# A change to a kernel

A Trainium2 kernel in raw Bass. Each change is traced through the code before it is run; then its result is given, and at the end why.

## The inputs

From the reference program:

~~~python
D_MODEL = 1024
BATCH = 1
SEQ = 256
DEPTH = 2
CHUNK = 64
EPS = 1e-6
GM_WIDTH = 1024
GM_GROUPS = 4
GM_BLOCK = 128
MLA_HEADS = 8
MLA_NOPE = 128
MLA_ROPE = 64
MLA_VDIM = 128
MLA_QK_DIM = MLA_NOPE + MLA_ROPE
MLA_Q_RANK = 384
MLA_KV_RANK = 256
MLA_WIDTH = MLA_HEADS * MLA_VDIM
ROPE_THETA = 10000.0
Q_BLOCK = 128
LRU_WIDTH = 1280
LRU_BLOCKS = 16
LRU_BW = LRU_WIDTH // LRU_BLOCKS
LRU_C = 8.0
CONV_W = 4
IN_SIZES = (GM_WIDTH, GM_WIDTH, GM_WIDTH, MLA_Q_RANK, MLA_KV_RANK, MLA_ROPE, MLA_WIDTH,
            LRU_WIDTH, LRU_WIDTH, D_MODEL, D_MODEL, D_MODEL)
N_IN = sum(IN_SIZES)
N_A = DEPTH // 2
N_B = DEPTH - N_A
POOL_WINDOWS = (2, 4, 8, 16)
POOL_GROUP = D_MODEL // len(POOL_WINDOWS)
N_HEADS = 16
HEAD_DIM = 64
N_KV_GROUPS = 4
HEADS_PER_GROUP = N_HEADS // N_KV_GROUPS
CMP_STRIDE = 16
CMP_LEN = 2 * CMP_STRIDE
CMP_HIDDEN = 128
SLC_BLOCK = 64
N_SELECT = 16
WINDOW = 512
Q_BLOCK_2 = 64
N_BRANCH = 3
ROPE_THETA_2 = 500000.0
ROT_DIM = HEAD_DIM // 4
D_FF = 2816
def setup_inputs(seed=0):
    out = dict(first_inputs(seed))
    for name, value in second_inputs(seed + 1).items():
        if name != "x":
            out[name + "_2"] = value
    return out
def setup_inputs(seed=0):
    import zlib
    import numpy as np
    out = dict(_drawn_inputs(seed))
    spreads = {}
    factors = {'gm_ln_g': 4.464,
     'gm_ln_b': 4.127,
     'gm_bs': 3.979,
     'mla_q_norm_g': 8.0,
     'mla_kv_norm_g': 8.0,
     'lru_b_a': 42.332,
     'lru_b_x': 24.612,
     'norm_kv_2': 8.0,
     'cmp_pos_k_2': 8.0,
     'cmp_pos_v_2': 4.129,
     'ffn_conv_b_2': 4.882,
     'norm_ple_2': 8.0}
    for name, (base, spread) in spreads.items():
        noise = np.random.default_rng([zlib.crc32(name.encode()), seed]).standard_normal(out[name].shape)
        drawn = base * np.exp(spread * noise) if base else spread * noise
        out[name] = __import__('jax').numpy.asarray(drawn.astype(out[name].dtype))
    for name, factor in factors.items():
        out[name] = (out[name] * factor).astype(out[name].dtype)
    return out
~~~

## The kernel

This version passes the check below. Parts that the changes do not touch are left out, as marked.

~~~python
import math
from collections import defaultdict
from contextlib import ExitStack
import numpy as np
import concourse.bass as bass
from concourse import mybir
F32 = mybir.dt.float32
F32R = mybir.dt.float32r
I32 = mybir.dt.int32
ACT = mybir.ActivationFunctionType
ALU = mybir.AluOpType
AX = mybir.AxisListType
P = 128
D = 1024
TOK = 256
TT = TOK // P
KT = D // P
# ... lines 18 to 20 left out
GM_GROUPS = 4
QR, KVR, ROPE, NOPE, VD, HEADS = 384, 256, 64, 128, 128, 8
QKD = NOPE + ROPE
LRU = 1280
LT = LRU // P
# ... lines 26 to 42 left out
FT = FF // P
# ... lines 44 to 131 left out
LAYER_ROWS = (("pre", KT), ("post", KT), ("qn", 3), ("kvn", 2), ("cw", CONV1 * LT), ("cb", LT),
              ("ba", LT), ("bx", LT), ("lam", LT))
# ... lines 134 to 152 left out
    def given(self, key, k=1):
        self.n[key] += k
        return k
    def taken(self, key, k=1):
        self.n[key] += k
        return self.n[key]
    def bank(self, ring, j=0):
        return (self.n[ring] + j) % 4 + (0 if ring == "J" else 4)
    def turn(self, ring, j=0):
        return (self.n[ring] + j) // 4 + 1
    def go(self, key, k):
        self.n[key] += k
def program(nc, slots, ins, out):
    ctx = ExitStack()
    with ctx:
# ... lines 168 to 177 left out
        def kb(n):
            return (None, [P, 256 * n], F32)
# ... lines 180 to 185 left out
        w_hi = [sb(f"w_hi{b}", [P, PIECE], F32R) for b in range(RING)]
        landing = overlay([(f"raw{b}", [P, PIECE], F32) for b in range(RING)])
        raw = [landing[f"raw{b}"] for b in range(RING)]
        w_lo = [sb(f"w_lo{b}", [P, PIECE], F32R) for b in range(RING)]
        rs = sb("rs", [P, TOK])
        cell = sb("cell", [P, 1])
        sink = sb("sink", [P, 1])
        hf = sb("hf", [P, 2, TOK])
        decay = sb("decay", [P, L, LT])
        dt1 = sb("dt1", [P, 4, L, LT])
        sm = sb("sm", [P, 4, 16])
        ln = sb("ln", [P, 8])
        o = overlay(
            [("R", [P, LT, TOK], F32), ("I", [P, LT, TOK], F32),
             ("cqv", [P, 5, TOK], F32), ("c_hi", [P, 5, TOK], F32R), ("c_lo", [P, 5, TOK], F32R),
             ("wg", [P, 2, 2, len(PAIRS), P], F32), ("kr", [P, TOK], F32), kb(1),
             ("q", [P, HEADS, TOK], F32), ("qr", [P, 4, TOK], F32), ("kn", [P, HEADS, TOK], F32),
             ("vm", [P, TT, HEADS * VD], F32), ("krz", [P, 2, TOK], F32), ("xc", [P, LT, TOK], F32),
             ("zc", [P, LT, TOK], F32)],
            [kb(20), ("S1", [P, HEADS, TOK], F32), ("S0", [P, HEADS, P], F32), ("p0T", [P, HEADS, P], F32),
             ("p1T", [P, 2, 4, P], F32), ("zb", [P, HEADS, TOK], F32),
             ("yb_hi", [P, KT, TOK], F32R), ("yb_lo", [P, KT, TOK], F32R),
             ("vT", [P, TT, GM], F32), ("lng", [P, GM], F32), ("lnb", [P, GM], F32),
             ("uz", [P, KT, TOK], F32), ("rec", [P, 1, TOK], F32), kb(4), ("yc_hi", [P, LT, TOK], F32R), ("yc_lo", [P, LT, TOK], F32R)],
            [kb(20), ("G", [P, KT, TOK], F32), ("ya_hi", [P, KT, TOK], F32R), ("ya_lo", [P, KT, TOK], F32R)],
            [kb(20), ("ws", [P, GM_GROUPS, P], F32), ("wsT", [P, GM_GROUPS, P], F32),
             ("bs", [P, GM_GROUPS, P], F32)],
            [kb(20), ("tok_in", [P, TT, D], F32), ("rows", [P, 7, P], F32)],
            [kb(20), (None, [P, KT, TOK], F32),
             ("hp", [P, KT, 8 + TOK], F32), ("ha", [P, KT, 8 + TOK], F32), ("hb", [P, KT, 8 + TOK], F32),
             ("hu", [P, KT, TOK], F32)],
            [(None, [P, 9, TOK], F32), ("p_hi", [P, L * 2, TOK], F32R), ("p_lo", [P, L * 2, TOK], F32R), kb(3),
             (None, [P, KT, TOK], F32),
             ("y2_hi", [P, FT, TOK], F32R), ("y2_lo", [P, FT, TOK], F32R), ("ua", [P, 2, TOK], F32),
             ("ug", [P, 2, TOK], F32), ("sg", [P, 2, TOK], F32)],
            [("p_in", [P, L, TT, 256], F32), ("pf", [P, L * 2, TOK], F32)],
            [("cos2", [P, TOK], F32), ("sin2", [P, TOK], F32), ("vsw", [P, TT, 2, 256], F32), ("gt", [P, TT, 48], F32),
             ("nm", [P, 2, 16], F32), ("sums", [P, 2, 16], F32), ("rg", [P, 2, 16], F32), ("cm", [P, 32], F32),
             ("pb", [P, 2], F32), ("kcz", [P, 2, NG, 16], F32)],
            [kb(17), ("ident_r", [P, P], F32R), ("causal_r", [P, P], F32R), ("rtmp", [P, 2, TOK], F32),
             ("om", [P, 2, TT, 256], F32), ("otmp", [P, 2, 256], F32), ("Tc", [P, TT, NH, 16], F32)],
            [kb(28), ("q2", [P, KT, TOK], F32), ("kr2", [P, 4, TOK], F32), ("kz", [P, 2, 4, 2, TOK], F32),
             ("h2_hi", [P, KT, TOK], F32R), ("h2_lo", [P, KT, TOK], F32R), ("gtT", [P, TOK], F32), ("tcT", [P, NG, TOK], F32),
             kb(1), ("w1", [P, 2, 16, P], F32), ("cc", [P, 2, 4, TOK], F32), ("w2", [P, 2, P], F32), ("ge", [P, 4, 60], F32),
             ("kcd", [P, 64], F32), ("posi", [P, TOK], I32), ("ang", [P, 4, TOK], F32), ("vcz", [P, NG, 256], F32)],
            [kb(56), ("t1T", [P, 4, 4, P], F32), ("t0T", [P, 4, 2, P], F32)],
            [kb(78), ("T1", [P, 2, 4, 2, TOK], F32), ("T0", [P, 2, 4, 2, P], F32)],
            [kb(102), (None, [P, 816], F32), ("TcP", [P, TT, NH, 32], F32)],
        )
        ps = [ctx.enter_context(nc.psum_tensor(f"bank{b}", [P, 512], F32)) for b in range(8)]
        sems = {n: ctx.enter_context(nc.semaphore(n)) for n in (
            [f"raw_full{b}" for b in range(RING)] + ["hi_done", "w_split", "w_begun"]
            + [f"full{b}" for b in range(8)] + [f"free{b}" for b in range(8)]
            + ["const_in", "x_in", "rows_zero", "rows_in", "par_ready", "x_ready", "sq", "mean_sq", "rstd", "hf_ready",
               "h_hi_done", "h_ready", "act_part", "dve_step", "act_step", "conv_ready", "cq_raw", "cq_f", "c_hi_done",
               "c_ready", "ms_c", "rstd_c", "kr_raw", "kr_ready", "qr_raw", "q_ready", "kv_ready", "gate_zero",
               "gate_in", "gate_used", "attn_dead", "s_ready", "p_exp", "p_ready", "pT_ready", "zb_ready", "y_f",
               "y_hi_done", "y_ready", "yc_f", "yc_hi_done", "yc_ready", "ln_sq", "ln_rstd", "m_hi_done", "v_ready", "ln_in", "ws_in", "wsT_ready", "vn_ready", "u_dead", "ln_part",
# ... lines 244 to 248 left out
        full, free = ([sems[f"{k}{b}"] for b in range(8)] for k in ("full", "free"))
        c = {k: cst[:, a:b] for k, (a, b) in CONST.items()}
        R, I, cqv, c_hi, c_lo, wg = o["R"], o["I"], o["cqv"], o["c_hi"], o["c_lo"], o["wg"]
        q, qr, kn, vm, kr, krz, xc, zc = o["q"], o["qr"], o["kn"], o["vm"], o["kr"], o["krz"], o["xc"], o["zc"]
        S1, S0, p0T, p1T, zb, yb_hi, yb_lo = (o[k] for k in ("S1", "S0", "p0T", "p1T", "zb", "yb_hi", "yb_lo"))
        vT, lng, lnb, uz, yc_hi, yc_lo = (o[k] for k in ("vT", "lng", "lnb", "uz", "yc_hi", "yc_lo"))
        rec = o["rec"]
        G, ya_hi, ya_lo, ws, wsT, bs = (o[k] for k in ("G", "ya_hi", "ya_lo", "ws", "wsT", "bs"))
# ... lines 257 to 276 left out
        def _(sp):
# ... lines 278 to 302 left out
            for l in range(L):
# ... lines 304 to 316 left out
                def square(label, t, c0):
                    for i in range(2):
                        for j in range(2):
                            load(j, rows_of(t, l, 0, KT, i * 2 * SW + (c0 + j * SW), SW))
                        w.go("S", 2)
                square("zb", w_in, COL_ZB)
                square("v", w_in, COL_V)
# ... lines 324 to 327 left out
                square("ga", w_in, COL_GA)
                square("a", ins["w_proj_a"], 0)
                square("gb", w_in, COL_GB)
                square("b", ins["w_proj_b"], 0)
                square("gc", w_in, COL_GC)
# ... lines 333 to 336 left out
                square("out", ins["w_out"], 0)
# ... lines 338 to 379 left out
        def _(pool):
# ... lines 381 to 415 left out
            for l in range(L):
# ... lines 417 to 429 left out
                pool.dma_start(ws[:, :, :], ins["gm_ws"][bass.ds(l, 1)].rearrange("a g i j -> i (a g) j"))\
                    .then_inc(sems["ws_in"], 16)
                pool.dma_start(bs[:, :, :].rearrange("p g j -> p (g j)"),
# ... lines 433 to 449 left out
        def _(pe):
# ... lines 451 to 465 left out
            def features(j, job, cols, act, k0=0, start=True, stop=True, ready=None, tiles=KT,
                         only=(0, 1), last_use=True, width=P):
                slot = w.n["S"] + j
                k_tiles, n = SLOTS[slot]
                hi, lo = act
                banks = [w.bank("J", job + t) for t in range(len(cols))]
                if start:
                    for t, bank in enumerate(banks):
                        pe.wait_ge(free[bank], w.turn("J", job + t))
                parts = [(half, k, ka) for half, (ka, kb) in enumerate(halves(k_tiles)) if half in only
                         for k in range(ka, kb)]
                for half, k, ka in parts:
                    if k == ka:
                        b = half_ready(slot, half)
                    if ready:
                        pe.wait_ge(sems[ready], w.value(ready, k0 + k + 1 - tiles))
                    for t, col in enumerate(cols):
                        mm = three(ps[banks[t]][0:width, 0:TOK], col(w_hi[b], k - ka, n), col(w_lo[b], k - ka, n),
                                   hi[:, k0 + k, :], lo[:, k0 + k, :],
                                   start and k == parts[0][1], stop and k == parts[-1][1],
                                   last_use and k == ka and t == 0)
                        if k == parts[-1][1] and stop:
                            mm.then_inc(sems[f"full{banks[t]}"], 1)
            def queries(j, job):
                slot = w.n["S"] + j
                for half, n in ((0, 2), (1, 1)):
# ... lines 492 to 495 left out
                    for k in range(3):
                        for t, bank in enumerate(banks):
                            at = (k * n + t) * P
                            mm = three(acc(bank), w_hi[b][:, at:at + P], w_lo[b][:, at:at + P],
                                       c_hi[:, k, :], c_lo[:, k, :], k == 0, k == 2, k == 0 and t == 0)
                            if k == 2:
                                mm.then_inc(sems[f"full{bank}"], 1)
            def tokens(j, job, act):
# ... lines 504 to 508 left out
                for half, (ka, kb) in enumerate(halves(k_tiles)):
                    b = half_ready(slot, half)
                    for k in range(ka, kb):
# ... lines 512 to 537 left out
            def keys_values(j, job, act):
                slot = w.n["S"] + j
                bs_ = [half_ready(slot, half) for half in range(2)]
                hi, lo = ([t[b][:, :].rearrange("p (h n) -> p h n", h=4) for b in bs_] for t in (w_hi, w_lo))
                for t in range(4):
                    bank = w.bank("J", job + t)
                    pe.wait_ge(free[bank], w.turn("J", job + t))
                    for k in range(2):
                        mm = three(acc(bank), hi[k][:, t, 0:NOPE], lo[k][:, t, 0:NOPE],
                                   act[0][:, k, :], act[1][:, k, :], k == 0, k == 1)
                    mm.then_inc(sems[f"full{bank}"], 1)
                for t in range(TT):
                    bank = w.bank("J", job + 4 + t)
                    pe.wait_ge(free[bank], w.turn("J", job + 4 + t))
                    for k in range(2):
                        mm = three(ps[bank][:, :], act[0][:, k, t * P:(t + 1) * P], act[1][:, k, t * P:(t + 1) * P],
                                   hi[k][:, :, NOPE:2 * P], lo[k][:, :, NOPE:2 * P], k == 0, k == 1, t == TT - 1)
                    mm.then_inc(sems[f"full{bank}"], 1)
            h = (h_hi, h_lo)
            TWO = [plain(0), plain(P)]
# ... lines 558 to 564 left out
            for l in range(L):
                norm_sum(G, KT, 2)
                w.go("h_ready", KT)
                for i in range(5):
                    features(0, 0, TWO, h, ready="h_ready")
                    features(1, 2, TWO, h)
                    w.go("S", 2), w.go("J", 4)
                features(0, 0, TWO, h)
                features(1, 2, [plain(0)], h)
                features(2, 3, TWO, h)
                features(3, 5, [plain(0, 64)], h, width=64)
                for job, t0, n in ((6, 0, 3), (7, 3, 2)):
                    b = w.bank("J", job)
                    pe.wait_ge(free[b], w.turn("J", job))
                    pe.wait_ge(sems["cq_raw"], w.taken("cq_raw", n))
                    for t in range(n):
                        mm = pe.matmul(acc(b), c["ones"], m[:, t0 + t, :], start=(t == 0), stop=(t == n - 1))
                    mm.then_inc(sems[f"full{b}"], 1)
                pe.wait_ge(sems["conv_ready"], w.taken("conv_ready", LT))
                pe.wait_ge(sems["gate_in"], w.taken("gate_in", 16 * 2 * len(gate_pieces())))
                for t in range(LT):
                    rep, o_ = t // 5, t % 5
                    near = [(n, i_) for n, (oo, i_) in enumerate(PAIRS) if oo == o_]
                    for g in range(2):
                        b = side()
                        for n, (pair, i_) in enumerate(near):
                            mm = pe.matmul(acc(b), wg[:, g, rep, pair, :], xc[:, 5 * rep + i_, :],
                                           start=(n == 0), stop=(n == len(near) - 1))
                        filled(mm, b)
                b = side()
                pe.wait_ge(free[w.bank("J", 5)], w.turn("J", 5) + 1)
                filled(pe.matmul(acc(b), c["swap1"], kr[:, :], start=True, stop=True), b)
                w.go("S", 4), w.go("J", 8)
# ... lines 598 to 611 stand in the diff
                    pe.wait_ge(free[w.bank("J", -j)], w.turn("J", -j) + 1)
                for j in range(4):
                    b = side()
                    for n in range(2):
                        hd = 2 * j + n
                        pe.matmul(ps[b][:, n * TOK:(n + 1) * TOK], q[:, hd, P:TOK], kn[:, hd, :], start=True, stop=False)
                        mm = pe.matmul(ps[b][:, n * TOK:(n + 1) * TOK], qr[:, j, P:TOK],
                                       krz[:, n, :], start=False, stop=True)
                    filled(mm, b)
                for j in range(2):
                    b = side()
                    for n in range(4):
                        hd = 4 * j + n
                        pe.matmul(ps[b][:, n * P:(n + 1) * P], q[:, hd, 0:P], kn[:, hd, 0:P], start=True, stop=False)
                        mm = pe.matmul(ps[b][:, n * P:(n + 1) * P], qr[:, hd // 2, 0:P],
                                       krz[:, hd % 2, 0:P], start=False, stop=True)
                    filled(mm, b)
                def square(label, act, ready=None):
                    for i in range(2):
                        for j in range(2):
                            features(j, 2 * j, TWO, act, ready=None if j else ready)
                        w.go("S", 2), w.go("J", 4)
                square("zb", h)
# ... lines 635 to 649 left out
                                           start=(k == 0), stop=(k == TT - 1))
                        filled(mm, b)
                turn_pair(0)
                turn_pair(1)
                pe.wait_ge(free[w.bank("K", -3)], w.turn("K", -3) + 1)
                pe.wait_ge(free[w.bank("K", -4)], w.turn("K", -4) + 1)
                pv(0, 2)
                turn_pair(2)
                pv(1, 4)
                turn_pair(3)
                pv(2, 4)
                pv(3, 3)
                pe.drain().then_inc(sems["attn_dead"], w.given("attn_dead"))
                for i in range(2):
                    for j in range(2):
                        tokens(j, 2 * j, h)
                    w.go("S", 2), w.go("J", 4)
                pe.wait_ge(sems["ws_in"], w.taken("ws_in", 32))
                transposes([ws[:, g, :] for g in range(GM_GROUPS)])
                for i in range(4):
# ... lines 670 to 675 stand in the diff
                    b = side()
                    for n in range(TT):
# ... lines 678 to 684 stand in the diff
                square("b", (yb_hi, yb_lo))
                pe.drain().then_inc(sems["b_used"], w.given("b_used"))
                square("gc", h)
                w.go("yc_ready", LT)
                for i in range(2):
                    for j in range(2):
                        ready = None if j else "yc_ready"
                        features(2 * j, 2 * j, TWO, (yc_hi, yc_lo), stop=False, ready=ready, tiles=LT)
                        features(2 * j + 1, 2 * j, TWO, (yc_hi, yc_lo), k0=5, start=False, ready=ready, tiles=LT)
                    w.go("S", 4), w.go("J", 4)
                w.go("m_ready", KT)
                square("out", h, "m_ready")
                norm_sum(G, KT, KT)
            w.go("f_ready", 2)
            norm_sum(G, KT, 2)
            pe.wait_ge(sems["p_in_done"], 16)
            for l in range(L):
                transposes([p_in[:, l, t, f * P:(f + 1) * P] for f in range(2) for t in range(TT)])
            pe.wait_ge(sems["u_ready"], w.taken("u_ready", KT))
            def pooled(g):
# ... lines 705 to 717 left out
            def ffn(l):
                norm_sum(G, KT, 4 if l else 2)
                w.go("h_ready", KT)
                for i in range(FT // 2):
                    features(0, 0, TWO, h, ready="h_ready")
                    features(1, 2, TWO, h)
                    w.go("S", 2), w.go("J", 4)
                w.go("f_ready", FT)
                for i in range(2):
                    for j in range(2):
                        for k, n in enumerate((8, 8, 6)):
                            features(3 * j + k, 2 * j, TWO, (y2_hi, y2_lo), k0=8 * k, start=k == 0, stop=k == 2,
                                     ready=None if j else "f_ready", tiles=FT)
# ... lines 731 to 733 left out
                for n in range(2):
                    features(0, 4 * n, [plain((4 * n + t) * P) for t in range(4)],
# ... lines 736 to 738 left out
                square("ple", h, "h_ready")
# ... lines 740 to 757 left out
            for j in range(4):
                features(j, 2 * j, TWO, h, ready=None if j else "h_ready")
# ... lines 760 to 777 left out
            features(0, 0, [plain(0, 48)], h2, width=48)
# ... lines 779 to 788 left out
            def query(g):
                features(g, 2 * g, TWO, h2)
# ... lines 791 to 923 left out
        def _(act):
            w = Walk(act, "act")
            def hi(j, half, ahead=2):
                slot = w.n["S"] + j + ahead
                if slot < len(SLOTS):
                    piece, b, size = piece_of(slot, half)
                    act.wait_ge(sems[f"raw_full{b}"], landed(piece))
                    act.copy(w_hi[b][:, 0:size], raw[b][:, 0:size]).then_inc(sems["hi_done"], 1)
# ... lines 932 to 942 left out
            def norm(src, squares_ready=False):
# ... lines 944 to 949 left out
                act.activation(rs[:, :], rs[:, :], ACT.Sqrt).then_inc(sems["rstd"], w.given("rstd"))
            def split_h():
                for t in range(KT):
                    act.wait_ge(sems["hf_ready"], w.taken("hf_ready"))
                    act.copy(h_hi[:, t, :], hf[:, t % 2, :]).then_inc(sems["h_hi_done"], w.given("h_hi_done"))
            act.wait_ge(sems["const_in"], 16)
            act.copy(sink[:, :], c["ones"][:, 0:1])
# ... lines 957 to 963 left out
            def root(i, tile0):
                t = dyn(i, 1, tile0)
                act.wait_ge(sems["sqrt_ask"], w.taken("sqrt_ask"))
                act.activation(R[:, t, :], R[:, t, :], ACT.Sqrt).then_inc(sems["sqrt_done"], w.given("sqrt_done"))
            def high_yc(i, tile0):
                t = dyn(i, 1, tile0)
                act.wait_ge(sems["yc_f"], w.taken("yc_f"))
                act.copy(yc_hi[:, t, :], R[:, t, :]).then_inc(sems["yc_hi_done"], w.given("yc_hi_done"))
            for l in range(L):
# ... lines 973 to 975 left out
                for i in range(5):
                    for n in range(2):
                        hi(0, n)
                        first_of("J", n, xc[:, dyn(i, 2, n), :], ACT.Identity,
                                 bias=par[:, bass.ds(l * P + (i * 2 + (ROW["cb"] + n)), 1)],
                                 scale=par[:, bass.ds(l * P + (i * 2 + (ROW["cw"] + 3 * LT + n)), 1)])
                    for n in range(2):
                        hi(1, n)
                        first_of("J", 2 + n, zc[:, dyn(i, 2, n), :], ACT.Sigmoid)
                    w.go("S", 2), w.go("J", 4)
                job = 0
                for j, nt in enumerate((2, 1, 2)):
                    for n in range(2):
                        hi(j, n)
                    for n in range(nt):
                        b = w.bank("J", job)
                        act.wait_ge(full[b], w.turn("J", job))
                        act.activation(m[:, job, :], acc(b), ACT.Square).then_inc(sems["cq_raw"], w.given("cq_raw"))
                        evac("J", job, cqv[:, job, :])
                        job += 1
                hi(3, 0)
                hi(3, 1)
                b = w.bank("J", 5)
# ... lines 999 to 1010 stand in the diff
                        ins_ = act.activation(dst[:, t, :], acc(b), ACT.Sigmoid, bias=vec(l, name, t))
                        ins_.then_inc(free[w.bank("K", 2 * t + g)], 1)
                    act.wait_ge(free[w.bank("K", 2 * t)], w.turn("K", 2 * t) + 1)
                    act.activation(R[:, t, :], R[:, t, :], ACT.Tanh,
                                          scale=decay[:, bass.ds(l, 1), t])\
                                              .then_inc(sems["tanh_ready"], w.given("tanh_ready"))
                w.go("K", 20 + 1 + 4)
                w.go("S", 4), w.go("J", 8)
                for j in range(4):
                    hi(j, 0)
                    evac("J", 3 * j, q[:, 2 * j, :])
                    evac("J", 3 * j + 1, q[:, 2 * j + 1, :])
                    hi(j, 1)
                    evac("J", 3 * j + 2, qr[:, j, :])
                w.go("S", 4), w.go("J", 12)
                for j in range(2):
                    for n in range(4):
                        evac("J", 6 * j + n, kn[:, 4 * j + n, :])
                    hi(j, 0)
                    hi(j, 1)
# ... lines 1031 to 1053 left out
                def y_tile(k, t, hi_part):
                    act.wait_ge(free[w.bank("K", k)], w.turn("K", k) + 1)
                    act.copy(hi_part[:, t, :], hf[:, t % 2, :]).then_inc(sems["y_hi_done"], w.given("y_hi_done"))
# ... lines 1057 to 1066 left out
                    for j in range(2):
                        hi(j, 0)
                        evac("J", 2 * j, vT[:, 0, bass.ds(i * 512 + j * SW, SW)])
                        hi(j, 1)
                        evac("J", 2 * j + 1, vT[:, 1, bass.ds(i * 512 + j * SW, SW)])
                    w.go("S", 2), w.go("J", 4)
                mf = m[:, :, :].rearrange("p (a b) n -> p a (b n)", a=2)
                act.wait_ge(sems["ln_part"], w.taken("ln_part"))
                for t in range(TT):
                    ins_ = act.activation(mf[:, t, :], vT[:, t, :], ACT.Square, accum_out=ln[:, 4 + t:5 + t])
                ins_.then_inc(sems["ln_sq"], w.given("ln_sq"))
                act.wait_ge(sems["ln_part"], w.taken("ln_part"))
                act.activation(ln[:, 6:8], ln[:, 6:8], ACT.Sqrt).then_inc(sems["ln_rstd"], w.given("ln_rstd"))
                w.go("K", 1)
                for i in range(4):
                    for n in range(2):
                        hi(0, n)
                        evac("J", n, uz[:, dyn(i, 2, n), :])
                    root(i, 0)
                    for n in range(2):
                        hi(1, n)
# ... lines 1088 to 1099 stand in the diff
                                evac("J", 2 * j + n, G[:, dyn(i, 4, 2 * j + n), :], ACT.Sigmoid)
                            if j == 0 and tile0 is not None:
                                root(i, tile0)
                        if tile0 is not None:
                            high_yc(i, tile0)
                        w.go("S", 2), w.go("J", 4)
                def idle(label, tile0=None):
                    for i in range(2):
                        for j in range(2):
                            for n in range(2):
                                hi(j, n)
                            if j == 0 and tile0 is not None:
                                root(i, tile0)
                        if tile0 is not None:
                            high_yc(i, tile0)
                        w.go("S", 2), w.go("J", 4)
                def evacuated_all():
                    for j in range(1, 5):
                        act.wait_ge(free[w.bank("J", -j)], w.turn("J", -j) + 1)
                gate("ga", 4)
                idle("a", 6)
# ... lines 1121 to 1125 left out
                for i in range(2):
                    for j in range(2):
# ... lines 1128 to 1131 left out
                        for n in range(2):
                            act.wait_ge(sems["m_f"], w.taken("m_f"))
                            t = dyn(i, 4, 2 * j + n)
                            act.copy(h_hi[:, t, :], m[:, t, :]).then_inc(sems["m_hi_done"], w.given("m_hi_done"))
# ... lines 1136 to 1153 left out
            for t in range(KT):
                act.wait_ge(sems["u_f"], w.taken("u_f"))
                act.copy(h_hi[:, t, :], hu[:, t, :]).then_inc(sems["u_hi_done"], w.given("u_hi_done"))
            for l in range(L):
                act.wait_ge(sems["pf_ready"], w.taken("pf_ready"))
                for f in range(2):
                    ins_ = act.copy(p_hi[:, 2 * l + f, :], pf[:, 2 * l + f, :])
# ... lines 1161 to 1170 left out
            def ffn(l):
# ... lines 1172 to 1174 left out
                for i in range(FT // 2):
# ... lines 1176 to 1187 left out
                    for n in range(2):
                        act.wait_ge(sems["f_f"], w.taken("f_f"))
                        act.copy(y2_hi[:, dyn(i, 2, n), :], ua[:, n:n + 1, :])\
# ... lines 1191 to 1223 left out
            act.copy(ident_r[:, :], c["ident"])
            act.copy(causal_r[:, :], c["causal1"][:, P:TOK]).then_inc(sems["masks_r"], 1)
            def split_h2(tiles):
                for t in tiles:
                    act.wait_ge(sems["hf_ready"], w.taken("hf_ready"))
                    act.copy(h2_hi[:, t, :], hf[:, t % 2, :]).then_inc(sems["h_hi_done"], w.given("h_hi_done"))
# ... lines 1230 to 1290 left out
            def high_o(g):
                b = w.bank("K", at(f"C{g}"))
                act.wait_ge(full[b], w.turn("K", at(f"C{g}")))
                act.copy(h_hi[:, 2 * g:2 * g + 2, :].rearrange("p a n -> p (a n)"), ps[b][:, :])\
# ... lines 1295 to 1330 left out
        def _(dve):
# ... lines 1332 to 1351 left out
                recip_mean(rs[:, :], acc(b), n, "K").then_inc(sems["mean_sq"], w.given("mean_sq"))
# ... lines 1353 to 1357 left out
            def h_tiles(src, gain, low=None, ready="h_ready", high=None, tiles=range(KT)):
                low, high = low or h_lo, high or h_hi
                def full(t):
                    dve.scalar_tensor_tensor(hf[:, t % 2, :], src[:, t, :], gain(t), rs[:, :],
# ... lines 1362 to 1364 left out
                for t in tiles:
                    if t + 1 in tiles:
                        if t > tiles[0]:
                            dve.wait_ge(sems[ready], w.value(ready))
                        full(t + 1)
                    dve.wait_ge(sems["h_hi_done"], w.taken("h_hi_done"))
                    dve.tensor_tensor(low[:, t, :], hf[:, t % 2, :], high[:, t, :].bitcast(F32),
                                      ALU.subtract).then_inc(sems[ready], w.given(ready))
# ... lines 1373 to 1386 left out
                dve.tensor_copy(par[:, 2 * u * P:2 * u * P + n], ps[b][:, 0:n]).then_inc(free[w.bank("K", 4 + u)], 1)
                dve.wait_ge(free[w.bank("K", 4 + u)], w.turn("K", 4 + u) + 1)
            w.go("K", 8)
            lam = par[:, 0:2 * P].rearrange("p (l n) -> p l n", l=2)[:, :, ROW["lam"]:ROW["lam"] + LT]
# ... lines 1391 to 1423 left out
            def begin(t):
                dve.wait_ge(sems["tanh_ready"], w.taken("tanh_ready"))
                dve.tensor_tensor(xc[:, t, :], xc[:, t, :], I[:, t, :], ALU.mult)
                ins_ = dve.tensor_scalar(rec[:, :, :], R[:, t, :], 1.0, None, ALU.add)
# ... lines 1428 to 1430 left out
                dve.reciprocal(rec[:, :, :], rec[:, :, :]).then_inc(sems["dve_step"], w.given("dve_step"))
                dve.wait_ge(sems["dve_step"], w.value("dve_step"))
            def finish(t):
                dve.wait_ge(sems["sqrt_done"], w.taken("sqrt_done"))
                dve.scalar_tensor_tensor(R[:, t, :], R[:, t, :], 2.0, rec[:, :, :], ALU.mult, ALU.mult)\
# ... lines 1436 to 1438 left out
                dve.tensor_scalar(I[:, t, :], rec[:, :, :], 2.0, -1.0, ALU.mult, ALU.add)\
# ... lines 1440 to 1448 left out
            def last(t):
                dve.wait_ge(sems["yc_hi_done"], w.taken("yc_hi_done"))
                dve.tensor_tensor(yc_lo[:, t, :], R[:, t, :], yc_hi[:, t, :].bitcast(F32), ALU.subtract)\
                    .then_inc(sems["yc_ready"], w.given("yc_ready"))
            for l in range(L):
                norm_h(x, lambda t: vec(l, "pre", t))
                for i in range(5):
                    for n in range(2):
                        lo(0, n)
                    for n in range(2):
# ... lines 1459 to 1461 left out
                        for d in range(1, CONV1):
                            ins_ = dve.scalar_tensor_tensor(
                                xc[:, t, d:TOK], ps[b][:, 0:TOK - d].rearrange("p (a n) -> p a n", a=1),
                                par[:, bass.ds(l * P + (i * 2 + (ROW["cw"] + (3 - d) * LT + n)), 1)],
# ... lines 1466 to 1479 left out
                dve.drain().then_inc(sems["conv_ready"], LT)
                for j in range(4):
                    lo(j, 0), lo(j, 1)
                for k, n in enumerate((QR, KVR)):
                    b = w.bank("J", 6 + k)
                    dve.wait_ge(full[b], w.turn("J", 6 + k))
                    ins_ = recip_mean(hf[:, k, :], acc(b), n, "J", 6 + k)
                ins_.then_inc(sems["ms_c"], w.given("ms_c"))
                dve.wait_ge(sems["rstd_c"], w.taken("rstd_c"))
                for t in range(5):
                    dve.scalar_tensor_tensor(cqv[:, t, :], cqv[:, t, :],
                                                    vec(l, "qn", t) if t < 3 else vec(l, "kvn", t - 3),
                                                    hf[:, t // 3, :], ALU.mult, ALU.mult)\
                                                        .then_inc(sems["cq_f"], w.given("cq_f"))
                for t in range(5):
                    dve.wait_ge(sems["c_hi_done"], w.taken("c_hi_done"))
                    dve.tensor_tensor(c_lo[:, t, :], cqv[:, t, :], c_hi[:, t, :].bitcast(F32), ALU.subtract)\
                        .then_inc(sems["c_ready"], w.given("c_ready"))
                w.go("S", 4), w.go("J", 8)
                w.go("K", 20)
                def rotate(t, k, first=False):
                    if not first:
                        dve.wait_ge(sems["q_ready"], w.value("q_ready"))
                    b = w.bank("K")
                    dve.wait_ge(full[b], w.turn("K"))
                    ins_ = dve.tensor_tensor(hf[:, k % 2, :], acc(b), c["sin1"], ALU.mult)
                    ins_.then_inc(free[w.bank("K")], 1)
                    dve.wait_ge(free[w.bank("K")], w.turn("K") + 1)
                    dve.tensor_tensor(t, t, c["cos1"], ALU.mult).then_inc(sems["dve_step"], w.given("dve_step"))
                    dve.wait_ge(sems["dve_step"], w.value("dve_step"))
                    dve.tensor_tensor(t, t, hf[:, k % 2, :], ALU.add).then_inc(sems["q_ready"], w.given("q_ready"))
                    w.go("K", 1)
                rotate(kr[:, :], 0, first=True)
                dve.wait_ge(sems["q_ready"], w.value("q_ready"))
                dve.memset(krz[0:64, 1, :], 0.0)
                dve.memset(krz[64:P, 0, :], 0.0)
                dve.tensor_copy(krz[0:64, 0, :], kr[0:64, :])
# ... lines 1517 to 1526 stand in the diff
                        dve.tensor_copy(vm[:, t, j * 512:(j + 1) * 512], ps[b][:, :])\
                            .then_inc(free[w.bank("J", 6 * j + 4 + t)], 1)
                    lo(j, 0), lo(j, 1)
                w.go("S", 2), w.go("J", 12)
                for j in range(4):
                    b = w.bank("K", j)
                    dve.wait_ge(full[b], w.turn("K", j))
                    ins_ = dve.scalar_tensor_tensor(S1[:, 2 * j:2 * j + 2, :],
                                                    ps[b][:, :].rearrange("p (a n) -> p a n", a=2), attn_scale,
                                                    c["mask1"].unsqueeze(1).to_broadcast([P, 2, TOK]), ALU.mult, ALU.add)
                    ins_.then_inc(free[w.bank("K", j)], 1)
                for j in range(2):
                    b = w.bank("K", 4 + j)
                    dve.wait_ge(full[b], w.turn("K", 4 + j))
                    ins_ = dve.scalar_tensor_tensor(S0[:, 4 * j:4 * j + 4, :],
                                                    ps[b][:, :].rearrange("p (a n) -> p a n", a=4), attn_scale,
                                                    c["mask0"].unsqueeze(1).to_broadcast([P, 4, P]), ALU.mult, ALU.add)
                    ins_.then_inc(free[w.bank("K", 4 + j)], 1)
                for j in range(6):
                    dve.wait_ge(free[w.bank("K", j)], w.turn("K", j) + 1)
# ... lines 1547 to 1575 left out
                def low_y(t, lo_part, hi_part):
                    dve.wait_ge(sems["y_hi_done"], w.taken("y_hi_done"))
                    dve.tensor_tensor(lo_part[:, t, :], hf[:, t % 2, :], hi_part[:, t, :].bitcast(F32),
                                             ALU.subtract).then_inc(sems["y_ready"], w.given("y_ready"))
                def yb_tile(k, t):
# ... lines 1581 to 1584 left out
                    dve.tensor_tensor(hf[:, t % 2, :], acc(b), zb[:, t, :], ALU.mult)\
# ... lines 1586 to 1588 left out
                for t in range(HEADS):
                    if t + 1 < HEADS:
                        yb_tile(order[t + 1], t + 1)
                    low_y(t, yb_lo, yb_hi)
# ... lines 1593 to 1616 left out
                ins_ = dve.tensor_copy(wsT[:, :, :].rearrange("p g n -> p (g n)"), ps[b][:, :])
                ins_.then_inc(free[w.bank("K")], 1)
                dve.wait_ge(free[w.bank("K")], w.turn("K") + 1)
                dve.memset(wsT[64:P, :, 0:64], 0.0).then_inc(sems["wsT_ready"], w.given("wsT_ready"))
                w.go("K", 1)
                for i in range(4):
# ... lines 1623 to 1634 left out
                    for n in range(2):
                        t = dyn(i, 2, n)
                        dve.wait_ge(free[w.bank("J", 2 + n)], w.turn("J", 2 + n) + 1)
                        dve.tensor_tensor(uz[:, t, :], uz[:, t, :], m[:, t, :], ALU.mult)
                    last(dyn(i, 1, 0))
                    w.go("S", 2), w.go("J", 4)
                dve.wait_ge(sems["ln_in"], w.taken("ln_in", 32))
                for t in range(TT):
                    dve.scalar_tensor_tensor(vT[:, t, :], vT[:, t, :], ln[:, 6 + t:7 + t], lng[:, :],
                                                  ALU.mult, ALU.mult).then_inc(sems["dve_step"], w.given("dve_step"))
                    dve.wait_ge(sems["dve_step"], w.value("dve_step"))
                for t in range(TT):
                    ins_ = dve.tensor_tensor(vT[:, t, :], vT[:, t, :], lnb[:, :], ALU.add)
                ins_.then_inc(sems["vn_ready"], w.given("vn_ready"))
                dve.wait_ge(sems["ws_in"], w.taken("ws_in", 32))
                dve.wait_ge(sems["yc_ready"], w.value("yc_ready"))
                def ya_tile(t):
                    dve.wait_ge(sems["y_ready"], w.value("y_ready"))
                    b = w.bank("K", t)
                    dve.wait_ge(full[b], w.turn("K", t))
                    ins_ = dve.tensor_tensor(hf[:, t % 2, :].rearrange("p (a n) -> p a n", a=2),
                                             acc(b).rearrange("p (a n) -> p a n", a=2),
                                             bs[:, t * GM_GROUPS // KT, :].unsqueeze(1).to_broadcast([P, 2, P]), ALU.add)
                    ins_.then_inc(free[w.bank("K", t)], 1)
# ... lines 1659 to 1672 stand in the diff
                            for n in range(2):
                                lo(j, n)
                            if j == 0 and tile0 is not None:
                                finish(dyn(i, 1, tile0))
                            for n in range(2):
                                evacuate(i, 2 * j + n)
                        if tile0 is not None:
                            last(dyn(i, 1, tile0))
                        w.go("S", 2), w.go("J", 4)
                def three_d(b):
                    return acc(b).rearrange("p (a n) -> p a n", a=1)
                def set_merged(i, k):
                    b = w.bank("J", k)
                    dve.wait_ge(full[b], w.turn("J", k))
                    t = dyn(i, 4, k)
                    dve.tensor_tensor(m[:, t, :], G[:, t, :], three_d(b), ALU.mult).then_inc(free[w.bank("J", k)], 1)
                def add_merged(i, k, j=None):
                    j = k if j is None else j
                    b = w.bank("J", j)
                    dve.wait_ge(full[b], w.turn("J", j))
                    t = dyn(i, 4, k)
                    dve.tensor_tensor(hf[:, k % 2:k % 2 + 1, :], G[:, t, :], three_d(b), ALU.mult)\
                        .then_inc(free[w.bank("J", j)], 1)
                    dve.wait_ge(free[w.bank("J", j)], w.turn("J", j) + 1)
                    return dve.tensor_tensor(m[:, t, :], m[:, t, :], hf[:, k % 2:k % 2 + 1, :], ALU.add)
                none = lambda i, k: None
                with_recurrence("ga", 4, none)
# ... lines 1700 to 1722 left out
                for t in range(KT):
                    dve.wait_ge(sems["x_ready"], w.value("x_ready"))
                    dve.scalar_tensor_tensor(hf[:, t % 2, :], m[:, t, :], vec(l, "post", t), rs[:, :],
                                                  ALU.mult, ALU.mult).then_inc(sems["dve_step"], w.given("dve_step"))
                    dve.wait_ge(sems["dve_step"], w.value("dve_step"))
                    dve.tensor_tensor(x[:, t, :], x[:, t, :], hf[:, t % 2, :], ALU.add)\
# ... lines 1729 to 1768 left out
                dve.tensor_copy(flat(pf[:, 2 * l:2 * l + 2, :]), ps[b][:, :]).then_inc(free[w.bank("K", l)], 1)
# ... lines 1770 to 1785 left out
            def add_x(label, slots):
# ... lines 1787 to 1858 left out
            dve.tensor_copy(pb[:, :], ps[b][:, 0:2]).then_inc(free[w.bank("K", at("bias"))], 1)
# ... lines 1860 to 1992 left out
                    dve.tensor_copy(dst, ps[b][:, :]).then_inc(free[w.bank("K", at(f"X{g}.{n}"))], 1)
# ... lines 1994 to 2085 left out
                dve.tensor_copy(flat(x[:, 2 * k:2 * k + 2, :]), ps[b][:, :]).then_inc(free[w.bank("K", k)], 1)
# ... lines 2087 to 2106 left out
~~~

## The check

Each version is built for the chip and then run in the instruction-level simulator with its race detector on. The run must end, and the outputs must be finite and agree with the reference within bounds. A version can fail by a data race, a semaphore race, a deadlock, NaN or inf, wrong values, a read of memory that it has not written, or a refusal by the build. The simulator fills memory that was never written with NaN and refuses most reads of bytes that still belong to an earlier tile.

## Change 1, to the kernel above

~~~diff
--- before.py
+++ after.py
@@ -598,14 +598,14 @@
                 pe.wait_ge(sems["c_ready"], w.taken("c_ready", 5))
                 for j in range(4):
                     queries(j, 3 * j)
+                w.go("S", 4), w.go("J", 12)
+                ckv = (c_hi[:, 3:5, :], c_lo[:, 3:5, :])
+                keys_values(0, 0, ckv)
                 for j in range(4):
                     b = side()
-                    pe.wait_ge(free[w.bank("J", 3 * j + 2)], w.turn("J", 3 * j + 2) + 1)
+                    pe.wait_ge(free[w.bank("J", 3 * j - 10)], w.turn("J", 3 * j - 10) + 1)
                     filled(pe.matmul(acc(b), c["swap1"], qr[:, j, :], start=True, stop=True), b)
-                w.go("S", 4), w.go("J", 12)
-                ckv = (c_hi[:, 3:5, :], c_lo[:, 3:5, :])
-                for j in range(2):
-                    keys_values(j, 6 * j, ckv)
+                keys_values(1, 6, ckv)
                 w.go("S", 2), w.go("J", 12)
                 pe.wait_ge(sems["q_ready"], w.taken("q_ready", 6))
                 for j in range(1, 5):
@@ -670,6 +670,11 @@
                     features(0, 0, TWO, h)
                     features(1, 2, TWO, h)
                     w.go("S", 2), w.go("J", 4)
+                def half_square(i, act, ready=None):
+                    for j in range(2):
+                        features(j, 2 * j, TWO, act, ready=None if j else ready)
+                    w.go("S", 2), w.go("J", 4)
+                half_square(0, h)
                 pe.wait_ge(sems["wsT_ready"], w.taken("wsT_ready"))
                 pe.wait_ge(sems["vn_ready"], w.taken("vn_ready"))
                 for t in range(KT):
@@ -678,7 +683,7 @@
                         mm = pe.matmul(ps[b][:, n * P:(n + 1) * P], vT[:, n, t * P:(t + 1) * P],
                                        wsT[:, t * GM_GROUPS // KT, :], start=True, stop=True)
                     filled(mm, b)
-                square("ga", h)
+                half_square(1, h)
                 w.go("y_ready", 2 * KT)
                 square("a", (ya_hi, ya_lo), "y_ready")
                 square("gb", h)
@@ -999,12 +1004,14 @@
                 act.wait_ge(full[b], w.turn("J", 5))
                 act.activation(kr[0:64, :], ps[b][0:64, 0:TOK], ACT.Identity)
                 evac("J", 5, kr[64:128, :], rows_=64)
-                act.wait_ge(sems["ms_c"], w.taken("ms_c"))
-                act.activation(hf[:, :, :], hf[:, :, :], ACT.Sqrt).then_inc(sems["rstd_c"], w.given("rstd_c"))
-                for t in range(5):
-                    act.wait_ge(sems["cq_f"], w.taken("cq_f"))
-                    act.copy(c_hi[:, t, :], cqv[:, t, :]).then_inc(sems["c_hi_done"], w.given("c_hi_done"))
                 for t in range(LT):
+                    if t == 2:
+                        act.wait_ge(sems["ms_c"], w.taken("ms_c"))
+                        act.activation(hf[:, :, :], hf[:, :, :], ACT.Sqrt).then_inc(sems["rstd_c"], w.given("rstd_c"))
+                    if t == 4:
+                        for k in range(5):
+                            act.wait_ge(sems["cq_f"], w.taken("cq_f"))
+                            act.copy(c_hi[:, k, :], cqv[:, k, :]).then_inc(sems["c_hi_done"], w.given("c_hi_done"))
                     for g, (dst, name) in enumerate(((R, "ba"), (I, "bx"))):
                         b = w.bank("K", 2 * t + g)
                         act.wait_ge(full[b], w.turn("K", 2 * t + g))
@@ -1088,12 +1095,15 @@
                         first_of("J", 2 + n, m[:, dyn(i, 2, n), :], ACT.Sigmoid)
                     high_yc(i, 0)
                     w.go("S", 2), w.go("J", 4)
-                for t in range(KT):
-                    act.wait_ge(sems["y_f"], w.taken("y_f"))
-                    act.copy(ya_hi[:, t, :], hf[:, t % 2, :]).then_inc(sems["y_hi_done"], w.given("y_hi_done"))
-                w.go("K", 8)
+                def high_ya():
+                    for t in range(KT):
+                        act.wait_ge(sems["y_f"], w.taken("y_f"))
+                        act.copy(ya_hi[:, t, :], hf[:, t % 2, :]).then_inc(sems["y_hi_done"], w.given("y_hi_done"))
+                    w.go("K", 8)
                 def gate(label, tile0):
                     for i in range(2):
+                        if label == "ga" and i == 1:
+                            high_ya()
                         for j in range(2):
                             for n in range(2):
                                 hi(j, n)
@@ -1517,10 +1527,11 @@
                 dve.tensor_copy(krz[64:P, 1, :], kr[64:P, :]).then_inc(sems["q_ready"], w.given("q_ready"))
                 for j in range(4):
                     lo(j, 0), lo(j, 1)
-                for j in range(4):
-                    rotate(qr[:, j, :], j)
                 w.go("S", 4), w.go("J", 12)
                 for j in range(2):
+                    if j == 1:
+                        for k in range(4):
+                            rotate(qr[:, k, :], k)
                     for t in range(TT):
                         b = w.bank("J", 6 * j + 4 + t)
                         dve.wait_ge(full[b], w.turn("J", 6 * j + 4 + t))
@@ -1659,14 +1670,17 @@
                     dve.wait_ge(free[w.bank("K", t)], w.turn("K", t) + 1)
                     dve.tensor_tensor(hf[:, t % 2, :], hf[:, t % 2, :], uz[:, t, :], ALU.mult)\
                         .then_inc(sems["y_f"], w.given("y_f"))
-                ya_tile(0)
-                for t in range(KT):
-                    if t + 1 < KT:
-                        ya_tile(t + 1)
-                    low_y(t, ya_lo, ya_hi)
-                w.go("K", 8)
+                def all_ya():
+                    ya_tile(0)
+                    for t in range(KT):
+                        if t + 1 < KT:
+                            ya_tile(t + 1)
+                        low_y(t, ya_lo, ya_hi)
+                    w.go("K", 8)
                 def with_recurrence(label, tile0, evacuate):
                     for i in range(2):
+                        if label == "ga" and i == 1:
+                            all_ya()
                         if tile0 is not None:
                             begin(dyn(i, 1, tile0))
                         for j in range(2):
~~~

### Trace

**1. The hunks.**
- PE, queries: `keys_values(0, 0, ckv)` now precedes the four `swap1` matmuls on `qr`. The index `3 * j + 2` becomes `3 * j - 10`. `keys_values(1, 6, ckv)` comes last. It touches J and K banks, `qr` and slots.
- PE, gm: a new `half_square`. Half 0 of "ga" runs before the `vT` x `wsT` matmuls.
- PE, gm: half 1 runs after them.
- ACT, gates: the `hf` Sqrt moves to t == 2 and the five `c_hi` copies to t == 4.
- ACT, gm: the `ya_hi` copies become `high_ya()`, called in `gate("ga")` at i == 1.
- DVE, kv: the four `qr` rotates move between the two `vm` passes.
- DVE, gm: the ya loop becomes `all_ya()`, called in `with_recurrence("ga")` at i == 1.

**2. Index of the moved J wait.** Let N be the J count before the queries. The old job was N + 3j + 2. After `w.go("J", 12)`, the new expression gives N + 12 + 3j - 10, the same job: N+2, N+5, N+8, N+11 for j = 0..3. `evac("J", 3 * j + 2, qr[:, j, :])` is the evacuation of exactly those jobs. The same bank and turn are awaited, so `qr` is written before PE reads it.

**3. Can the kv order deadlock?** `keys_values(0)` fills jobs 12..15, freed by ACT's `kn` evacuations. Jobs 16 and 17 need 12 and 13 freed, which ACT does without a DVE step. DVE copies 16 and 17 to `vm`, runs `lo(0, ..)`, then rotates. On PE the rotation takes four K jobs, numbers 1..4 after the `kr` job. Job 4 reuses `kr`'s bank, freed by DVE's earlier `rotate(kr[:, :], 0, first=True)`. PE therefore needs no new rotate to reach `keys_values(1)`. Jobs 18..21 need 14..17 freed: ACT frees 14 and 15, and DVE's first `vm` pass, ahead of the rotates, frees 16 and 17. No cycle shows. The raw landing waits are left out, but PE's slot order is unchanged.

**4. Rotate operands.** Each rotate waits `full[b]` of its K bank. PE issued that matmul after waiting for the `qr` evacuation, so DVE's read and in-place write of `qr` follow both ACT's write and PE's read. `hf` is guarded by the wait on `q_ready`, and `vm` shares no bytes with `qr` in the first overlay list. `q_ready` still totals 1 + 1 + 4 = 6 before the scores, which matches `w.taken("q_ready", 6)`.

**5. ACT's moved Sqrt and copies.** Could ACT's gate work starve DVE? DVE gives `ms_c` after J jobs 6 and 7, which PE fills before its gate matmuls. At t = 2 ACT needs `ms_c`, and before that it has served K jobs 0..3. At t = 4 it takes five `cq_f`, which DVE gives after `rstd_c`. PE waits `c_ready` only after all gate matmuls, and those need ACT's K frees at t = 0..9. At t = 4 ACT waits only on DVE, which does not wait on PE by then beyond jobs already filled. `R` and `I` occupy 0 to 20 KiB per partition and `cqv`/`c_hi` start at 20, so nothing overlaps. This part closes.

**6. Where do `G`, `ws` and `wsT` lie?** A tile of `TOK` floats is 256 x 4 = 1 KiB per partition, and `kb(20)` is 20 KiB. The third list is `[kb(20), ("G", [P, KT, TOK], F32), ...]`, so G is at 20..28 KiB, `ya_hi` at 28..36 and `ya_lo` at 36..44. The fourth is `[kb(20), ("ws", ...), ("wsT", ...), ("bs", ...)]`. Each is 4 x 128 x 4 = 2 KiB, giving `ws` 20..22, `wsT` 22..24 and `bs` 24..26. G tiles 2 and 3 are therefore exactly the bytes of `wsT`, and tiles 4 and 5 those of `bs`.

**7. Who writes G now, and when?** ACT in `gate("ga")` at i = 0 does `evac("J", 2 * j + n, G[:, dyn(i, 4, 2 * j + n), :], ACT.Sigmoid)`. `high_ya()` runs only at i == 1, so nothing holds i = 0 back.
- j = 0: jobs 0 and 1 go to tiles 0 and 1, bytes 20..22 KiB. These cover `ws`, whose PE transposes are over (the PE stream has passed them and DVE's `wsT_ready` follows).
- j = 1: jobs 2 and 3 go to tiles 2 and 3, bytes 22..24 KiB, the whole of `wsT`.

**8. Who still reads `wsT`?** PE issues `half_square(0, h)`, filling J jobs 0..3, and only then `pe.matmul(ps[b][:, n * P:(n + 1) * P], vT[...], wsT[:, t * GM_GROUPS // KT, :], ...)`. Groups run t = 0,1 → 0 up to t = 6,7 → 3, 16 matmuls in all. Tile 2 of G (22..23 KiB) covers groups 0 and 1, and tile 3 (23..24) covers groups 2 and 3.

**9. Does any wait order the two?** ACT's evacuation waits for `full` of J jobs 2 and 3, which PE increments before the `wsT` matmuls. The printed ACT lines between are `hi` and `root`, which wait on raw landings and DVE's `sqrt_ask`. DVE asks for it from `begin(dyn(i, 1, tile0))` at i = 0, now ahead of `all_ya()`, so it does not imply the ya matmuls are complete. PE waits `wsT_ready` (given long before), `vn_ready` and K frees; none comes from ACT's G write. In the old version `square("ga", h)` followed the reads on PE, and ACT's eight `y_f` waits preceded every G write. Both orders are gone for half 0.

**10. Could a K free throttle order it anyway?** The ya matmuls t = 4..7 wait for K banks that DVE frees in `ya_tile`, inside `all_ya()` at i == 1. DVE gets there after finishing i = 0, including `last(dyn(i, 1, tile0))`, which needs `yc_hi_done`; ACT gives that in `high_yc(i, tile0)`, after its four i = 0 evacuations. So the matmuls for t = 4..7 come after G tile 3 has replaced groups 2 and 3, and they multiply by sigmoid values. For t = 0..3 (groups 0 and 1) nothing orders read against write. The unordered pair exists on every schedule, with wrong values behind it.

**11. `bs` and the second half.** G tiles 4 and 5 are written at i = 1 after `high_ya()`, whose eight `y_f` waits follow DVE's reads of `bs`. This half is ordered.

**12. Deadlock in the gm part.** PE half 0 needs J frees from ACT's earlier work. The first four ya banks need no new DVE step. DVE reaches `all_ya()` after ACT's i = 0 work, and ACT reaches `high_ya()` likewise. DVE's `low_y` and ACT's copies alternate as before. No cycle shows.

**13. Weighing.** The kv and gate moves hold. The "ga" move lets ACT write G tiles 2 and 3 over `wsT` with no order against PE's reads at t = 0..3. The race detector should meet the unordered accesses first, before the product for t = 4..7. The forecast is a data race on `wsT`/`G` in SBUF.

Verdict before the run: it fails with a data race (chance of passing: 3 in 100).

### Result

The version failed with a data race.

~~~text
RaceCondition: Single-core race (core 0)
WRITE(G) without proper synchronization with prior op READ(wsT) which is PE instruction #1849, but this WRITE is only synchronized with PE instructions through #1842.
Prior Instruction I-3288 :  PE Matmult out=[dt.float32@bank4_set+128:[[512, 128], [1, 128]]] in=[dt.float32@wsT_set:[[512, 128], [1, 128]], dt.float32@vT_set+1152:[[2048, 128], [1, 128]]] start_tensor_calc=True stop_tensor_calc=True tile_size=(128, 128) tile_position=(0, 0)  update:S[full4]++1
Current Instruction I-14617 : ACT Activation wait:S[full2]>=22 out=[dt.float32@G_set+512:[[2048, 128], [1, 256]]] in=[dt.float32@bank2_set:[[512, 128], [1, 256]], 0, 1, 0] func=ActivationFunctionType.Sigmoid  update:S[free2]++1
~~~

## Trying a fix

Steps 6 to 9 found this: ACT's sigmoid on `full2` writes `G_set+512`, tile 2, over `wsT`. PE #1849 reads it at `vT_set+1152` (t=1, n=1); ACT covers only #1842. Disjoint bytes keep the early half without an added wait. `rec`'s `kb(4)` padding has room.

~~~diff
--- before.py
+++ after.py
@@ -207,7 +207,8 @@
              ("yb_hi", [P, KT, TOK], F32R), ("yb_lo", [P, KT, TOK], F32R),
              ("vT", [P, TT, GM], F32), ("lng", [P, GM], F32), ("lnb", [P, GM], F32),
-             ("uz", [P, KT, TOK], F32), ("rec", [P, 1, TOK], F32), kb(4), ("yc_hi", [P, LT, TOK], F32R), ("yc_lo", [P, LT, TOK], F32R)],
+             ("uz", [P, KT, TOK], F32), ("rec", [P, 1, TOK], F32), ("wsT", [P, GM_GROUPS, P], F32), kb(2),
+             ("yc_hi", [P, LT, TOK], F32R), ("yc_lo", [P, LT, TOK], F32R)],
             [kb(20), ("G", [P, KT, TOK], F32), ("ya_hi", [P, KT, TOK], F32R), ("ya_lo", [P, KT, TOK], F32R)],
-            [kb(20), ("ws", [P, GM_GROUPS, P], F32), ("wsT", [P, GM_GROUPS, P], F32),
+            [kb(20), ("ws", [P, GM_GROUPS, P], F32), kb(2),
              ("bs", [P, GM_GROUPS, P], F32)],
             [kb(20), ("tok_in", [P, TT, D], F32), ("rows", [P, 7, P], F32)],
~~~

`wsT` takes 89..91 KiB; `kb(2)` keeps `yc_hi` at 93 and `bs` at 24. The earlier tenant is likely the end of `vm`, whose PE reads precede the transposes that DVE awaits. `G` tiles 2 and 3 then meet no live bytes, and tiles 4 and 5 still follow `high_ya()`. The risk is a hidden tenant of the padding, or a second fault in the moved kv, gate or ya work. The printed orders make a pass likely. Chance of passing: 87 in 100.

The patched version passed the check.

The pass confirms that moving `wsT` clears the reported conflict, with the moved kv, gate and ya work kept; the patched version was not run on a chip. The patch cures the fault, adds no wait and gives up only 2 KiB of padding. `bs` needs no mending. That `vm` held those bytes before rests on the left-out `PAIRS`. No hunk was tested alone.

## Why change 1 failed

The rule that decides the case comes from the code and the message: tiles of different overlay lists share bytes wherever their offsets meet, so the writer's wait has to cover the last read of those bytes. In the kernel before the change `wsT` was protected: `square("ga", h)` stood after its reads on PE, and ACT took eight `y_f` before `gate("ga")` wrote G.

The Trainium skill's architecture overview calls unsynchronised access by independent engines a real hazard. A chip would be harmed, since the matmuls for t = 4..7 wait for banks freed after the overwrite (not run).

The trace in hindsight. The forecast was right. Steps 6 to 9 decided it.

Step 5 has two slips. "`cqv`/`c_hi` start at 20" holds only for `cqv`; `c_hi` starts at 25 KiB. "those need ACT's K frees at t = 0..9" is too wide: the last K job before the `c_ready` wait is job 20, which reuses job 16's bank, so the need ends at t = 8. The body of `side()` is left out, so this rests on the ring of four. Neither slip alters the conclusion.

Step 12 credits all the J frees that half 0 needs to ACT. For jobs 2 and 3 of the preceding loop ACT uses `first_of`, which in the conv loop leaves the bank for DVE to read, so those two frees probably come from DVE (its lines are left out). They precede `with_recurrence` in DVE's order, so the conclusion stands.

The wrong products for t = 4..7 in step 10 are the same fault and were not run; the patched version removes them by its layout. It keeps the moved order and thereby settles the deadlock doubts of steps 3, 5 and 12 in the simulator.

To carry over. When a change moves a producer of one overlaid buffer ahead of reads of another, compute the byte ranges in every overlay list and check that the writer's wait covers the last read of the shared bytes.
